# A change to a kernel

A Trainium2 kernel in Tile. Each change is traced through the code before it is run; then its result is given, and at the end why.

## The inputs

From the reference program:

~~~python
D_MODEL = 2048
BATCH = 1
SEQ = 256
DEPTH = 2
NSA_HEADS = 8
NSA_KV_HEADS = 2
NSA_HEAD_DIM = 64
NSA_GROUP = NSA_HEADS // NSA_KV_HEADS
NSA_WIDTH = NSA_HEADS * NSA_HEAD_DIM
NSA_KV_WIDTH = NSA_KV_HEADS * NSA_HEAD_DIM
CMP_LEN = 32
CMP_STRIDE = 16
CMP_HIDDEN = 256
SLC_BLOCK = 64
SLC_TOPK = 16
WINDOW = 512
Q_BLOCK = 128
ROPE_THETA = 500000.0
ROPE_DIMS = NSA_HEAD_DIM // 4
S5_WIDTH = 512
S5_GROUP_CH = 16
S5_GROUPS = S5_WIDTH // S5_GROUP_CH
S5_STATE = 64
GDN_HEADS = 8
GDN_HEAD_DIM = 128
GDN_WIDTH = GDN_HEADS * GDN_HEAD_DIM
GDN_CONV = 4
GDN_CHUNK = 64
MIX_WIDTH = NSA_WIDTH + S5_WIDTH + GDN_WIDTH
D_FF = 5504
FFN_CONV = 3
EPS = 1e-6
NEG_BIG = -1e30
IN_SPLITS = (NSA_WIDTH,) + (NSA_KV_WIDTH,) * 6 + (3 * NSA_HEADS, S5_WIDTH, 3 * GDN_WIDTH, GDN_WIDTH, GDN_HEADS, GDN_HEADS)
IN_COLS = sum(IN_SPLITS)
kernel_name = 'hymba_nsa_s5_gdn_convffn'
~~~

The reference program's inputs, by name, type and shape:

~~~text
x: float32 [1, 256, 2048]
attn_norm: float32 [2, 2048]
w_in: float32 [2, 2048, 5928]
nsa_q_norm: float32 [2, 64]
nsa_kc_norm: float32 [2, 64]
nsa_ks_norm: float32 [2, 64]
nsa_kw_norm: float32 [2, 64]
cmp_pe: float32 [2, 32, 64]
cmp_k_w1: float32 [2, 32, 64, 256]
cmp_k_w2: float32 [2, 256, 64]
cmp_v_w1: float32 [2, 32, 64, 256]
cmp_v_w2: float32 [2, 256, 64]
nsa_out_norm: float32 [2, 512]
s5_lam_re: float32 [2, 32, 64]
s5_lam_im: float32 [2, 32, 64]
s5_log_dt: float32 [2, 32]
s5_b_re: float32 [2, 32, 64, 16]
s5_b_im: float32 [2, 32, 64, 16]
s5_c_re: float32 [2, 32, 16, 64]
s5_c_im: float32 [2, 32, 16, 64]
s5_d: float32 [2, 512]
s5_w_glu: float32 [2, 512, 512]
s5_out_norm: float32 [2, 512]
gdn_conv: float32 [2, 4, 3072]
gdn_a_log: float32 [2, 8]
gdn_dt_bias: float32 [2, 8]
gdn_norm: float32 [2, 128]
w_out: float32 [2, 2048, 2048]
ffn_norm: float32 [2, 2048]
ffn_w_in: float32 [2, 2048, 11008]
ffn_conv: float32 [2, 3, 11008]
ffn_conv_b: float32 [2, 11008]
ffn_w_out: float32 [2, 5504, 2048]
~~~

## The kernel

This version passes the check below. Parts that the changes do not touch are left out, as marked.

~~~python
import numpy as np
import concourse.bass as bass
import concourse.tile as tile
from concourse import mybir
F32 = mybir.dt.float32
F32R = mybir.dt.float32r
BF16 = mybir.dt.bfloat16
AF = mybir.ActivationFunctionType
OP = mybir.AluOpType
AX = mybir.AxisListType
PSUM = bass.MemoryType.PSUM
DEPTH = 2
D = 2048
T = 256
KT = D // 128
FF = 5504
NF = FF // 128
EPS = 1e-6
# ... lines 19 to 25 stand in the diff
LEVELS = (32, 64, 128)
C_Q, C_KC, C_VC, C_KS, C_VS, C_KW, C_VW = 0, 512, 640, 768, 896, 1024, 1152
C_NG, C_U, C_QKV, C_Z, C_A, C_B = 1280, 1304, 1816, 4888, 5912, 5920
def _cut(kts, n):
    kts = list(kts)
    m = -(-len(kts) // n)
    q, r = divmod(len(kts), m)
    out, at = [], 0
    for i in range(m):
# ... lines 35 to 38 left out
def _gemm_parts(kts):
    return _cut(kts, 8)
def _weights():
    u = []
    for i, (a, b) in enumerate(XS_KT):
        u.append((("xs", i), (b - a) * 296))
    def cols(*keys):
        for c in keys:
            for i, p in enumerate(_gemm_parts(range(KT))):
# ... lines 48 to 63 stand in the diff
        for c in range(16):
            for i, p in enumerate(_gemm_parts(ks)):
                u.append((("wo", o, c, i), len(p) * 128))
    for hf, fs in enumerate(HALVES):
        for f in fs:
            for s in "gu":
                for i, p in enumerate(_gemm_parts(range(KT))):
                    u.append((("f" + s, f, i), len(p) * 128))
        for c in range(16):
            for i, p in enumerate(_gemm_parts(fs)):
                u.append((("fo", hf, c, i), len(p) * 128))
    off, at = {}, 0
# ... lines 76 to 79 left out
def _pack_weights(inp, l, off, total):
    out = np.empty(total, np.float32)
    def put(key, a):
        o, n = off[key]
        out[o:o + 128 * n].reshape(128, n)[...] = a.reshape(128, n)
    w = inp["w_in"][l].reshape(KT, 128, -1).transpose(1, 0, 2)
    xs = np.r_[C_VS:C_VS + 128, C_VW:C_VW + 128, C_NG:C_NG + 24, C_A:C_A + 8, C_B:C_B + 8]
    for i, (a, b) in enumerate(XS_KT):
        put(("xs", i), w[:, a:b, xs])
    heads = np.arange(64)
    def cols(key, idx, src, kts):
        for i, p in enumerate(_gemm_parts(kts)):
            put(key + (i,), src[:, p][:, :, idx])
    r = np.arange(128)
    for nm, c in (("kc", C_KC), ("vc", C_VC), ("ks", C_KS), ("kw", C_KW)):
        cols((nm,), slice(c, c + 128), w, range(KT))
    for g in range(4):
        cols(("q", g), np.r_[C_Q + 64 * g + heads, C_Q + 64 * (4 + g) + heads], w, range(KT))
        cols(("u", g), slice(C_U + 128 * g, C_U + 128 * g + 128), w, range(KT))
# ... lines 99 to 108 stand in the diff
    for c in range(2):
        for i in range(8):
            put(("z", c, i), w[:, 2 * i:2 * i + 2, C_Z + 512 * c:C_Z + 512 * c + 512])
    wo = inp["w_out"][l]
    perm = np.concatenate([np.r_[64 * g + heads, 64 * (4 + g) + heads] for g in range(4)] + [np.arange(512, D)])
    wo = wo[perm].reshape(KT, 128, D).transpose(1, 0, 2)
    for o, ks in enumerate(OUT_KT):
        for c in range(16):
            cols(("wo", o, c), slice(128 * c, 128 * c + 128), wo, ks)
    wi = inp["ffn_w_in"][l].reshape(KT, 128, 2 * FF).transpose(1, 0, 2)
    wf = inp["ffn_w_out"][l].reshape(NF, 128, D).transpose(1, 0, 2)
    for hf, fs in enumerate(HALVES):
        for f in fs:
            cols(("fg", f), slice(128 * f, 128 * f + 128), wi, range(KT))
            cols(("fu", f), slice(FF + 128 * f, FF + 128 * f + 128), wi, range(KT))
        for c in range(16):
            cols(("fo", hf, c), slice(128 * c, 128 * c + 128), wf, fs)
    return out
def _place(items):
    off, at = {}, 0
# ... lines 129 to 131 left out
    return off, np.ascontiguousarray(np.concatenate([a for _, a in items], axis=1), dtype=np.float32)
def _constants():
    f = np.float32
    p = np.arange(128)
    col, row = p[None, :], p[:, None]
    it = []
    it.append(("ident", np.eye(128, dtype=f)))
    it.append(("mgt", (row > col).astype(f)))
    it.append(("mle", (row <= col).astype(f)))
    it.append(("ones", np.ones((128, 128), f)))
    it.append(("blk2", (row // 64 == np.arange(2)[None, :]).astype(f) / f(64)))
    perm = np.zeros((128, 128), f)
    for b in (0, 64):
        for d in range(8):
            perm[b + d + 8, b + d] = -1
            perm[b + d, b + d + 8] = 1
    it.append(("perm", perm))
    half = 8
    inv = (f(500000.0) ** (-np.arange(half, dtype=f) / f(half))).astype(f)
    def rope(pos):
        ang = pos.astype(f)[None, :] * inv[:, None]
        c, s = np.ones((128, len(pos)), f), np.zeros((128, len(pos)), f)
        for b in (0, 64):
            for o in (0, 8):
                c[b + o:b + o + 8] = np.cos(ang)
                s[b + o:b + o + 8] = np.sin(ang)
        return c, s
    c, s = rope(np.arange(T))
    it += [("rc", c), ("rs", s)]
    c, s = rope(16 * np.arange(16) + 16)
    it += [("kcc", c), ("kcs", s)]
    n = np.arange(16)
# ... lines 164 to 173 stand in the diff
    it.append(("eyeb", np.broadcast_to(np.eye(BASE, dtype=f).reshape(1, -1), (128, BASE * BASE))))
    it.append(("mneg", np.where(col > row, NEG, 0).astype(f)))
    it.append(("mhalf", np.full((128, 16), -0.5, f)))
    it.append(("phalf", np.full((128, 4), 0.5, f)))
    it.append(("euler", np.full((128, 16), np.e, f)))
    return _place(it)
def _params(inp, l):
    def colsof(a, n):
        return a.reshape(n, 128).T
    def rowsof(a):
        return np.broadcast_to(a.reshape(1, -1), (128, a.size))
    def twice(a):
        return np.concatenate([a, a]).reshape(128, 1)
    it = [("an", colsof(inp["attn_norm"][l], 16))]
    for nm in ("q", "kc", "ks", "kw"):
        it.append(("g" + nm, twice(inp[f"nsa_{nm}_norm"][l])))
    it.append(("gno", inp["nsa_out_norm"][l].reshape(2, 4, 64).transpose(0, 2, 1).reshape(128, 4)))
    it.append(("gso", colsof(inp["s5_out_norm"][l], 4)))
    it.append(("sd", colsof(inp["s5_d"][l], 4)))
    it.append(("gcv", inp["gdn_conv"][l].reshape(4, 24, 128).transpose(2, 1, 0).reshape(128, 96)))
    it.append(("alog", rowsof(inp["gdn_a_log"][l])))
    it.append(("dtb", rowsof(inp["gdn_dt_bias"][l])))
    it.append(("gdnn", rowsof(inp["gdn_norm"][l])))
    ft = [("fn", colsof(inp["ffn_norm"][l], 16))]
    ft.append(("fcv", inp["ffn_conv"][l].reshape(3, 86, 128).transpose(2, 1, 0).reshape(128, 258)))
    ft.append(("fcb", colsof(inp["ffn_conv_b"][l], 86)))
    def state(a):
        return a.reshape(16, 2, 64).transpose(1, 2, 0).reshape(128, 16)
    it.append(("lre", state(inp["s5_lam_re"][l])))
    it.append(("lim", state(inp["s5_lam_im"][l])))
    it.append(("ldt", state(np.broadcast_to(inp["s5_log_dt"][l][:, None], (32, 64)))))
    it.append(("pe", inp["cmp_pe"][l].reshape(2, 16, 64).transpose(0, 2, 1).reshape(128, 16)))
    for nm in "kv":
        it.append((f"w2{nm}", inp[f"cmp_{nm}_w2"][l].reshape(2, 128, 64).transpose(1, 0, 2).reshape(128, 128)))
    off, out = {}, {}
    for nm, items in (("parm", it), ("parf", ft)):
        o, out[nm] = _place(items)
        off.update({k: (nm,) + v for k, v in o.items()})
    return off, out
def _s5_mats(inp, l):
    out = np.zeros((4, 2, 64, 16, 2, 16), np.float32)
    for i, nm in enumerate(("b_re", "b_im", "c_re", "c_im")):
        a = inp["s5_" + nm][l]
        a = a.transpose(1, 0, 2) if i < 2 else a.transpose(2, 0, 1)
        a = a.reshape(64, 16, 2, 16)
        for gp in range(2):
            out[i, gp, :, :, gp] = a[:, :, gp]
    return np.ascontiguousarray(out.reshape(4, 128, 512).transpose(1, 0, 2))
class _K:
# ... lines 223 to 226 left out
    def c(self, name):
        a, b = self.coff[name]
        return self.cst[:, a:b]
    def p(self, name, j=None, n=1):
        which, a, b = self.poff[name]
        par = getattr(self, which)
        return par[:, a:b] if j is None else par[:, a + j:a + j + n]
# ... lines 234 to 236 left out
    def mm(self, out, lhsT, rhs, start=True, stop=True):
        self.nc.tensor.matmul(out, lhsT, rhs, start=start, stop=stop)
    def mps(self, tag="m"):
        return self.psm.tile([128, 512], F32, name="mps" + tag, tag=tag, bufs=1 if tag == "m" else 2)
# ... lines 241 to 244 left out
        ps = self.mps("h")
# ... lines 246 to 250 left out
        nc.gpsimd.tensor_tensor(r, t, self.c("mhalf")[:, 0:2], OP.pow)
        return t, r
    def spread(self, r):
        ps = self.mps("h")
# ... lines 255 to 260 left out
    def load(self, key):
        o, n = self.woff[key]
        w = self.ap[f"w{self.l}"]
        raw = self.wp.tile([128, 1024], F32, name="raw", tag="raw", bufs=3)
        self.nc.sync.dma_start(raw[:, :n], bass.AP(tensor=w.tensor, offset=o, ap=[[n, 128], [1, n]]))
        return raw, n
    def weight(self, key):
        raw, n = self.load(key)
# ... lines 269 to 272 left out
    def product(self, key, kts, xh, xl):
        ps = self.psg.tile([128, 512], F32, name="gps", tag="g")[:, 0:256]
        parts = _gemm_parts(kts)
        n, i = len(list(kts)), 0
        for j, part in enumerate(parts):
            hi, lo = self.weight(key + (j,))
            for m, k in enumerate(part):
                h, o = hi[:, 128 * m:128 * m + 128], lo[:, 128 * m:128 * m + 128]
                self.mm(ps, h, xh[k], start=(i == 0), stop=False)
                self.mm(ps, h, xl[k], start=False, stop=False)
                self.mm(ps, o, xh[k], start=False, stop=(i == n - 1))
                i += 1
        return ps
    def product_tok(self, units, xh, xl, n, after=lambda i: None):
        ps = [self.psg.tile([128, 512], F32, name="gps", tag="g")[:, 0:n] for _ in range(2)]
        for i, (key, a, b) in enumerate(units):
            hi, lo = self.weight(key)
            for k in range(a, b):
                h, o = hi[:, (k - a) * n:(k - a + 1) * n], lo[:, (k - a) * n:(k - a + 1) * n]
                for t in range(2):
                    s = slice(128 * t, 128 * t + 128)
                    self.mm(ps[t], xh[k][:, s], h, start=(k == 0), stop=False)
                    self.mm(ps[t], xh[k][:, s], o, start=False, stop=False)
                    self.mm(ps[t], xl[k][:, s], h, start=False, stop=(k == KT - 1))
            after(i)
        return ps
    def xparts(self, gain):
        nc = self.nc
        xh, xl = [], []
# ... lines 302 to 308 left out
    def slot(self, name, dt=F32):
        return self.kp.tile([128, T], dt, name=name, tag="slot")
# ... lines 311 to 317 left out
        s = self.xp.tile([128, T], F32, name="sq", tag="sq", bufs=1)
# ... lines 319 to 333 left out
    def norm(self, acc):
        t, r = self.tokstat(acc, 1.0 / D, EPS)
        ps = self.spread(r)
        R = self.xp.tile([128, T], F32, name="R", tag="R", bufs=1)
        self.nc.scalar.activation(out=R, in_=ps[:, 0:256], func=AF.Copy)
        return t, r, R
    def conv(self, ps, R, tap, n, bias, pool, name):
# ... lines 341 to 345 left out
        if bias is None:
            nc.scalar.activation(out=a, in_=p, func=AF.Identity, scale=tap(n - 1))
        else:
            nc.scalar.activation(out=a, in_=p, func=AF.Identity, scale=tap(n - 1), bias=bias)
# ... lines 350 to 352 left out
    def ffn(self, last):
        nc, tc = self.nc, self.tc
        xh, xl = self.xparts("fn")
        _, _, R = self.norm(self.acc)
        with tc.tile_pool(name="ffn", bufs=2, reuse_waits="tile") as fp, \
                tc.tile_pool(name="ffg", bufs=23, reuse_waits="tile") as gp:
            for hf, fs in enumerate(HALVES):
                gh, gl = {}, {}
                for f in fs:
                    out = []
                    for s, j in (("g", f), ("u", NF + f)):
                        ps = self.product(("f" + s, f), range(KT), xh, xl)
                        out.append(self.conv(ps, R, lambda i: self.p("fcv", 3 * j + i), 3,
                                             self.p("fcb", j), fp, "cva" + s))
                    sg = fp.tile([128, T], F32, name="sg", tag="sg")
                    nc.scalar.activation(out=sg, in_=out[0], func=AF.Silu)
                    g = fp.tile([128, T], F32, name="gg", tag="gg")
# ... lines 370 to 375 left out
                for c in range(16):
                    ps = self.product(("fo", hf, c), fs, gh, gl)
# ... lines 378 to 380 left out
    def out_proj(self, o, xh, xl):
        nc = self.nc
        if o:
            self.acc = self.squares()
        for c in range(16):
            ps = self.product(("wo", o, c), OUT_KT[o], xh, xl)
            nc.vector.tensor_tensor(self.x[c], ps, self.x[c], OP.add)
            if o:
                self.add_square(self.acc, c)
    def later(self, *fs):
        self.queue.extend(fs)
    def step(self, n=1):
        for _ in range(min(n, len(self.queue))):
            self.queue.pop(0)()
    def pool(self, name, bufs, side="left", **k):
        p = self.tc.tile_pool(name=name, bufs=bufs, side=side, reuse_waits="tile", **k)
        return p, p.__enter__()
    def close(self, p):
        p.__exit__(None, None, None)
    def mixers(self, xh, xl, kept):
        nc, tc = self.nc, self.tc
        mx = self.mx
        self.queue = []
        self.er, self.r, self.R = self.norm(self.acc)
        self.og = mx.tile([128, 2, 1024], F32, name="og")
        self.so = mx.tile([128, 4, T], F32, name="so")
        self.vns = mx.tile([128, 2, 256], F32, name="vns")
        self.gates = mx.tile([128, 2, 24], F32, name="gates")
        self.gg = mx.tile([128, 2, 8], F32, name="gg_")
        self.beta = mx.tile([128, 2, 8], F32, name="beta")
# ... lines 411 to 461 stand in the diff
                if k < 4:
                    self.split_to(mh[k], ml[k], self.no[:, k, :])
                elif k < 8:
                    self.split_to(mh[k], ml[k], self.so[:, k - 4, :])
                else:
                    pt = self.psg.tile([128, 512], F32, name="gps", tag="g")[:, 0:256]
                    for a in range(2):
# ... lines 469 to 477 stand in the diff
        self.close(gdn)
    def small_columns(self, ps):
        nc = self.nc
        lg = self.small([2, 40], "lg")
        for a in range(2):
            r = self.r[:, a:a + 1]
            nc.scalar.activation(out=self.vns[:, a, :], in_=ps[a][:, 0:256], func=AF.Identity, scale=r)
            nc.vector.tensor_scalar(lg[:, a, :], ps[a][:, 256:296], r, None, OP.mult)
        th = self.small([2, 24], "th")
        nc.scalar.activation(out=th, in_=lg[:, :, 0:24], func=AF.Tanh, scale=0.5)
        nc.vector.tensor_scalar(self.gates, th, 0.5, 0.5, OP.mult, OP.add)
        tb = self.small([2, 8], "tb")
        nc.scalar.activation(out=tb, in_=lg[:, :, 32:40], func=AF.Tanh, scale=0.5)
        nc.vector.tensor_scalar(self.beta, tb, 0.5, 0.5, OP.mult, OP.add)
        xa = self.small([2, 8], "xa")
        dtb = self.p("dtb").rearrange("p (o h) -> p o h", o=1).to_broadcast([128, 2, 8])
# ... lines 494 to 498 left out
        nc.gpsimd.tensor_tensor(e, eu, na, OP.pow)
# ... lines 500 to 512 left out
        nc.gpsimd.tensor_tensor(ea, self.c("euler")[:, 0:8], self.p("alog"), OP.pow)
        eab = ea.rearrange("p (o h) -> p o h", o=1).to_broadcast([128, 2, 8])
        nc.vector.scalar_tensor_tensor(self.gg, s, -1.0, eab, OP.mult, OP.mult)
    def windows(self, nm, raw):
        nc = self.nc
        t2 = self.ns.tile([128, 2, T], F32, name="t2" + nm)
        for kv in range(2):
            src = raw[64 * kv:64 * kv + 64, :]
            nc.gpsimd.dma_start(t2[0:64, kv, 0:240], src[:, 0:240])
            nc.gpsimd.dma_start(t2[64:128, kv, 0:240], src[:, 16:256])
            nc.vector.tensor_copy(t2[:, kv, 240:256], self.p("pe"))
        setattr(self, "t2" + nm, t2)
# ... lines 525 to 578 stand in the diff
        a = pool.tile(shape, F32, name=name + "a")
        nc.scalar.activation(out=x, in_=src, func=AF.Copy)
        nc.scalar.activation(out=a, in_=src, func=AF.Square)
        nc.vector.tensor_scalar(a, a, 0.044715, 1.0, OP.mult, OP.add)
        nc.vector.tensor_tensor(a, a, x, OP.mult)
        nc.scalar.activation(out=a, in_=a, func=AF.Tanh, scale=float(np.sqrt(2.0 / np.pi)))
        flat = out if len(out.shape) == 2 else out.rearrange("p a b -> p (a b)")
        nc.vector.scalar_tensor_tensor(flat, a, 1.0, x, OP.add, OP.mult)
    def rope(self, x, n, pool):
        nc = self.nc
        for j in range(0, n, 2):
            rp = self.mps("h")
            self.mm(rp, self.c("perm"), x[:, j:j + 2, :].rearrange("p a t -> p (a t)"))
            t = pool.tile([128, 2, T], F32, name="rt", tag="rt", bufs=2)
            bc = lambda a: a.rearrange("p (o t) -> p o t", o=1).to_broadcast([128, 2, T])
            nc.vector.tensor_tensor(t, rp.rearrange("p (a t) -> p a t", a=2), bc(self.c("rs")), OP.mult)
            nc.gpsimd.tensor_tensor(x[:, j:j + 2, :], x[:, j:j + 2, :], bc(self.c("rc")), OP.mult)
            nc.vector.tensor_tensor(x[:, j:j + 2, :], x[:, j:j + 2, :], t, OP.add)
    def nsa_keys(self, ks, kw):
        nc = self.nc
        self.kk = kk = self.ns.tile([128, 2, T], F32, name="kk")
        st = self.mps("h")
        for j, k in enumerate((ks, kw)):
            sq = self.slot("ksq")
            nc.scalar.activation(out=sq, in_=k, func=AF.Square)
            for a in range(2):
                self.mm(st[:, 4 * j + 2 * a:4 * j + 2 * a + 2], sq[:, 128 * a:128 * a + 128], self.c("blk2"))
        f = self.ns.tile([128, 2, 2, 2], F32, name="kf")
        ff = f.rearrange("p j a k -> p (j a k)")
        nc.vector.tensor_scalar(ff, st[:, 0:8], EPS, None, OP.add)
        nc.gpsimd.tensor_tensor(ff, ff, self.c("mhalf")[:, 0:8], OP.pow)
        fp = self.mps("h")
        for j in range(2):
            for a in range(2):
                o = 256 * j + 128 * a
                for kv in range(2):
                    self.mm(fp[64 * kv:64 * kv + 64, o:o + 128], f[:, j, a, kv:kv + 1].to_broadcast([128, 64]),
                            self.c("ident"))
        for j, (k, g) in enumerate(((ks, "gks"), (kw, "gkw"))):
            nc.vector.scalar_tensor_tensor(kk[:, j, :], k, self.p(g), fp[:, 256 * j:256 * j + 256], OP.mult, OP.mult)
        self.rope(kk, 2, self.ns)
    def nsa_queries_begin(self):
        self.qg = self.ns.tile([128, 4, T], F32, name="qg")
        self.qr = self.qg
        self.qst = self.small([2, 4, 2], "qst")
    def nsa_query(self, g, ps):
        nc = self.nc
        sq = self.slot("qsq")
        nc.scalar.activation(out=sq, in_=ps, func=AF.Square)
        nc.scalar.activation(out=self.qg[:, g, :], in_=ps, func=AF.Identity, scale=self.p("gq"))
        st = self.mps("h")
        for a in range(2):
            self.mm(st[:, 2 * a:2 * a + 2], sq[:, 128 * a:128 * a + 128], self.c("blk2"))
        nc.vector.tensor_copy(self.qst[:, :, g, :], st[:, 0:4].rearrange("p (a k) -> p a k", a=2))
    def nsa_attend(self):
        nc, ns = self.nc, self.ns
        self.rope(self.qg, 4, ns)
        sc = self.small([2, 4, 2], "qsc")
        q16 = lambda t: t.rearrange("p a g k -> p (a g k)")
        eq = self.small([2], "eq")
        nc.vector.tensor_scalar(eq, self.er, EPS, None, OP.mult)
        for a in range(2):
            v = lambda t: t[:, a].rearrange("p g k -> p (g k)")
            nc.vector.tensor_scalar(v(sc), v(self.qst), eq[:, a:a + 1], None, OP.add)
        nc.gpsimd.tensor_tensor(q16(sc), q16(sc), self.c("mhalf"), OP.pow)
        nc.vector.tensor_scalar(q16(sc), q16(sc), 0.125, None, OP.mult)
        cs = [self.mps("h")[:, 0:128].rearrange("p (a g n) -> p a g n", a=2, g=4) for _ in range(2)]
        for kv in range(2):
            r = slice(64 * kv, 64 * kv + 64)
            for a in range(2):
                for g in range(4):
                    self.mm(cs[kv][:, a, g, 0:15], self.qr[r, g, 128 * a:128 * a + 128], self.kcm[r, 0:15])
        pc = ns.tile([128, 2, 8, 15], F32, name="pc")
        for a in range(2):
            big = [128, 8, 15]
            up = lambda t: t.rearrange("p (h o) -> p h o", o=1).to_broadcast(big)
            msk = lambda nm: self.c(nm)[:, 16 * a:16 * a + 15].rearrange("p (o n) -> p o n", o=1).to_broadcast(big)
            w = pc[:, a]
            for kv in range(2):
                nc.vector.tensor_tensor(w[:, 4 * kv:4 * kv + 4], cs[kv][:, a, :, 0:15],
                                        sc[:, a, :, kv:kv + 1].to_broadcast([128, 4, 15]), OP.mult)
            nc.vector.tensor_tensor(w, w, msk("cadd"), OP.add)
            m = self.small([8], "cm")
            nc.vector.tensor_reduce(m, w, AX.X, OP.max)
            nc.vector.tensor_tensor(w, w, up(m), OP.subtract)
            nc.scalar.activation(out=w, in_=w, func=AF.Exp)
            nc.vector.tensor_tensor(w, w, msk("cmul"), OP.mult)
            nc.vector.tensor_reduce(m, w, AX.X, OP.add)
            nc.vector.tensor_scalar(m, m, 1e-30, None, OP.max)
            nc.vector.reciprocal(m, m)
# ... lines 669 to 676 stand in the diff
            for kv in range(2):
                ct = self.mps("s")
                for g in range(4):
                    nc.tensor.transpose(ct[0:15, 128 * g:128 * g + 128], pc[:, a, 4 * kv + g, :], self.c("ident"))
                t = ns.tile([128, 512], F32, name="pt", tag="pt", bufs=3)
                nc.scalar.activation(out=t[0:15, :], in_=ct[0:15, :], func=AF.Copy)
                cts.append(t)
            for r, t in zip(halves, cts):
                self.mm(O[r, :], self.vcm[0:15, r], t[0:15, :], start=True, stop=False)
            P = []
            for kv, r in enumerate(halves):
                for g in range(4):
                    sp = self.mps("h")
                    s = sp[:, 0:2 * nk].rearrange("p (b k) -> p b k", b=2)
                    self.mm(s, self.qr[r, g, 128 * a:128 * a + 128], self.kk[r, :, 0:nk], start=True, stop=False)
                    self.mm(s[:, :, 128 * a:128 * a + 128], self.identb,
                            self.mnegb.rearrange("p (o k) -> p o k", o=1).to_broadcast([128, 2, 128]),
                            start=False, stop=True)
                    scal = sc[:, a, g, kv:kv + 1]
# ... lines 696 to 698 left out
                    p = ns.tile([128, 2, T], F32, name="pp", tag="pp", bufs=8)
                    ls = self.small([2], "ls")
                    for b in range(2):
                        nc.scalar.activation(out=p[:, b, 0:nk], in_=s[:, b, :], func=AF.Exp, scale=scal,
                                             bias=mx[:, b:b + 1], accum_out=ls[:, b:b + 1])
                    nc.vector.reciprocal(ls, ls)
                    h = 4 * kv + g
# ... lines 706 to 709 left out
            for b in range(2):
                for kt in range(a + 1):
                    pts = []
                    for kv in range(2):
                        tp = self.mps("s")
                        for g in range(4):
                            nc.tensor.transpose(tp[:, 128 * g:128 * g + 128],
                                                P[4 * kv + g][:, b, 128 * kt:128 * kt + 128], self.c("ident"))
                        t = ns.tile([128, 512], F32, name="pt", tag="pt", bufs=3)
                        if kv:
                            nc.vector.tensor_copy(t, tp)
                        else:
                            nc.scalar.activation(out=t, in_=tp, func=AF.Copy)
                        pts.append(t)
                    for kv, r in enumerate(halves):
                        self.mm(O[r, :], self.vns[:, kt, 128 * b + 64 * kv:128 * b + 64 * kv + 64], pts[kv],
                                start=False, stop=(b == 1 and kt == a))
            sq = ns.tile([128, 512], F32, name="osq", tag="rt", bufs=2)
            nc.scalar.activation(out=sq, in_=O, func=AF.Square)
            nc.vector.tensor_tensor(sq[:, 0:256], sq[:, 0:256], sq[:, 256:512], OP.add)
            nc.vector.tensor_tensor(sq[:, 0:128], sq[:, 0:128], sq[:, 128:256], OP.add)
            st = self.mps("s")
            self.mm(st[:, 0:1], sq[:, 0:128], self.c("ones")[:, 0:1])
            f = self.small([1], "of")
            nc.vector.tensor_scalar(f, st[:, 0:1], 1.0 / 512, EPS, OP.mult, OP.add)
            nc.gpsimd.tensor_tensor(f, f, self.c("mhalf")[:, 0:1], OP.pow)
            fp = self.mps("s")
            self.mm(fp[:, 0:128], f.to_broadcast([128, 128]), self.c("ident"))
            fs = ns.tile([128, 128], F32, name="ofs", tag="ofs", bufs=2)
            nc.scalar.activation(out=fs, in_=fp[:, 0:128], func=AF.Copy)
# ... lines 740 to 742 left out
    def s5t(self, dt=F32):
        return self.s5.tile([128, 512], dt, name="s5tmp", tag="s5tmp", bufs=4)
    def s5_tables(self):
        nc = self.nc
        s5 = self.s5
# ... lines 748 to 755 left out
        st = lambda n: self.sm.tile([128, 16], F32, name="s5" + n, tag="s5" + n, bufs=1)
# ... lines 757 to 814 left out
        pc, pq = cs, sn
        n = 1
        t2 = st("t2")
        while n < SCAN:
            m = 512 // n if n > 32 else 16
            for a in range(0, 16, m):
                b = a + m
                t_ = self.s5t()[:, 0:m * n].rearrange("p (q t) -> p q t", q=m)
                C, S = tb[:, 0, a:b, 0:n], tb[:, 1, a:b, 0:n]
# ... lines 824 to 838 left out
            pc, pq = nc_, ns_
# ... lines 840 to 842 left out
    def s5_tile(self, ct):
        xs = {}
        for q in range(4):
            self.later(lambda q=q: xs.__setitem__(q, self.s5_pair(ct, q)))
        self.later(lambda: self.s5_out(ct, xs))
    def s5_pair(self, ct, q):
        nc, s5 = self.nc, self.s5
# ... lines 850 to 866 left out
        for c in range(NS):
# ... lines 868 to 870 left out
            if c < NS - 1:
# ... lines 872 to 874 left out
                pc, pq = self.pend[0][:, pr:pr + 1], self.pend[1][:, pr:pr + 1]
# ... lines 876 to 887 left out
    def s5_out(self, ct, xs):
        nc, s5 = self.nc, self.s5
# ... lines 890 to 902 left out
    def s5_finish(self):
        nc, s5 = self.nc, self.s5
        gh, gl, w = [], [], []
        st = {}
        def parts():
            for ct in range(4):
                ho = s5.tile([128, 512], F32R, name="tX", tag="tX", bufs=5)
                h, o = ho[:, 0:256], ho[:, 256:512]
                self.split_to(h, o, self.so[:, ct, :])
                gh.append(h)
                gl.append(o)
        def gate(ct):
            if ct == 0:
                w.extend(self.weight(("glu", i)) for i in range(2))
                st["acc"] = s5.tile([128, T], F32, name="s5acc")
            acc = st["acc"]
            ps = self.mps()[:, 0:256]
            for k in range(4):
                o = 512 * (k % 2) + 128 * ct
                hi, lo = w[k // 2][0][:, o:o + 128], w[k // 2][1][:, o:o + 128]
                self.mm(ps, hi, gh[k], start=(k == 0), stop=False)
                self.mm(ps, hi, gl[k], start=False, stop=False)
                self.mm(ps, lo, gh[k], start=False, stop=(k == 3))
            t = s5.tile([128, T], F32, name="s5t", tag="s5y")
            nc.scalar.activation(out=t, in_=ps, func=AF.Tanh, scale=0.25)
            y = self.so[:, ct, :]
            nc.vector.scalar_tensor_tensor(y, t, 1.0, y, OP.add, OP.mult)
            if ct == 0:
                nc.scalar.activation(out=acc, in_=y, func=AF.Square)
            else:
                q = s5.tile([128, T], F32, name="s5q", tag="s5a")
                nc.scalar.activation(out=q, in_=y, func=AF.Square)
                nc.gpsimd.tensor_tensor(acc, acc, q, OP.add)
        def norm():
            _, r = self.tokstat(st["acc"], 1.0 / 512, 16 * EPS)
            fp = self.spread(r)
            for ct in range(4):
                y = self.so[:, ct, :]
                nc.vector.scalar_tensor_tensor(y, y, self.p("gso", ct), fp[:, 0:256], OP.mult, OP.mult)
        self.later(parts, lambda: [gate(ct) for ct in range(4)], norm)
# ... lines 943 to 955 left out
    def gdn_head(self, h):
# ... lines 957 to 962 left out
        g1, g2 = self.gg[:, 0, h:h + 1], self.gg[:, 1, h:h + 1]
# ... lines 964 to 981 left out
        S = self.small([2], "gS")
        for a, p_ in enumerate((pa, pb)):
            j = gd.tile([128, 128], F32, name="junk", tag="junk", bufs=1)
            nc.vector.scalar_tensor_tensor(j, p_[:, 0:128], 1.0, self.c("ident"), OP.mult, OP.mult,
                                           accum_out=S[:, a:a + 1])
# ... lines 987 to 999 left out
        vp = self.mps("h")
        for a in range(2):
            nc.tensor.transpose(vp[:, 128 * a:128 * a + 128], self.vt[:, 128 * a:128 * a + 128], self.c("ident"))
        for a in range(2):
            nc.scalar.activation(out=self.vb[:, e, a, :], in_=vp[:, 128 * a:128 * a + 128], func=AF.Identity,
                                 scale=sk[:, a:a + 1])
        qs = self.slot("qs")
        nc.scalar.activation(out=qs, in_=kq[1], func=AF.Square)
        sp = self.mps("h")
# ... lines 1009 to 1013 left out
    def gdn_solve(self, h0):
        nc, gd = self.nc, self.gd
        nq, vb, fe = self.nq, self.vb, self.fe
        ident = self.c("ident")
        diag = bass.AP(tensor=nq.tensor, offset=nq.offset, ap=[nq.ap[0], [768, 2], [512, 2], [1, 128]])
        tl = lambda n: gd.tile([128, 512], F32, name=n, tag=n)
        at = lambda t, j: t[:, 128 * j:128 * j + 128]
# ... lines 1021 to 1083 left out
        nc.gpsimd.tensor_tensor(f, f, self.c("mhalf")[:, 0:4], OP.pow)
# ... lines 1085 to 1089 left out
    def gdn_gate(self, c, ps):
        nc, gd = self.nc, self.gd
        gn = self.p("gdnn").rearrange("p (o d) -> p o d", o=1).to_broadcast([128, 4, 128])
        for a in range(2):
            zr = self.zr[:, a:a + 1]
            t = gd.tile([128, 512], F32, name="zt", tag="gw", bufs=1)
            nc.scalar.activation(out=t, in_=ps[a], func=AF.Tanh, scale=zr)
            nc.vector.scalar_tensor_tensor(t, t, 1.0, ps[a], OP.add, OP.mult)
            nc.vector.scalar_tensor_tensor(self.og[:, a, 512 * c:512 * c + 512].rearrange("p (h d) -> p h d", h=4),
                                           t.rearrange("p (h d) -> p h d", h=4), zr, gn, OP.mult, OP.mult)
    def run(self):
        nc, tc = self.nc, self.tc
        pool = lambda name, bufs, **k: tc.tile_pool(name=name, bufs=bufs, **k)
        with pool("const", 1) as cp, pool("par", 1) as self.pp, pool("w", 3) as self.wp, \
# ... lines 1104 to 1108 left out
            kept = self.ap["x"]
# ... lines 1110 to 1115 left out
            nc.vector.tensor_copy(self.identb, self.c("ident"))
            nc.vector.tensor_copy(self.mnegb, self.c("mneg"))
            parts = self.xparts("an")
# ... lines 1119 to 1124 left out
            for l in range(self.depth):
# ... lines 1126 to 1136 left out
                else:
                    kept = dr.tile([128, KT, T], F32, name=f"kept{l}")
                    for k in range(KT):
                        nc.sync.dma_start(kept[:, k, :], self.x[k])
                    parts = self.xparts("an")
    def residual(self, src):
        self.x = [self.slot("x") for k in range(KT)]
        for k in range(KT):
            self.nc.sync.dma_start(self.x[k], src[:, k, :])
    def params(self, name):
        a = self.ap[f"{name}{self.l}"]
        t = self.pp.tile([128, a.shape[1]], F32, name=name, tag=name)
        self.nc.scalar.dma_start(t, a)
        return t
def _arrays(inputs, depth=DEPTH):
    inp = {k: np.asarray(v) for k, v in inputs.items()}
# ... lines 1153 to 1174 left out
~~~

## The check

Each version is built for the chip and then run in the instruction-level simulator with its race detector on. The run must end, and the outputs must be finite and agree with the reference within bounds. A version can fail by a data race, a semaphore race, a deadlock, NaN or inf, wrong values, a read of memory that it has not written, or a refusal by the build. The simulator fills memory that was never written with NaN and refuses most reads of bytes that still belong to an earlier tile. Tile gives a tile its slot at its first write; tiles of one tag take their slots in the order in which the code first writes them, while other ready work may be reordered; a deadlock over slots is found when the kernel is built.

## Change 1, to the kernel above

~~~diff
--- before.py
+++ after.py
@@ -19,7 +19,9 @@
 NEG = -1e30
 HALVES = (range(0, 22), range(22, 43))
 XS_KT = ((0, 3), (3, 6), (6, 9), (9, 12), (12, 14), (14, 16))
-OUT_KT = (list(range(14)), [14, 15])
+OUT_KT = (list(range(4, 14)), [14, 15, 0, 1, 2, 3])
+ORDER = ("xs u0 u1 u2 u3 S( h0 z0 h1 g0 h2 h3 g2 z1 h4 h5 g4 S) N( kc vc ks kw key h6 cmp h7 g6 q0 q1 q2 q3 att a0 a1 "
+         "res p0 o0 p1 o1 N)").split()
 SCAN = 128
 NS = T // SCAN
 BASE = 16
@@ -48,16 +50,19 @@
                 u.append((c + (i,), len(p) * 128))
     def head(h):
         cols(("gq", h), ("gk", h), ("gv", h))
-    cols(("kc",), ("vc",), ("ks",), ("kw",), *[("q", g) for g in range(4)])
-    for s in "kv":
-        for i in range(4):
-            u.append((("w1" + s, i), 4 * 256))
-    cols(*[("u", i) for i in range(4)])
-    for c in range(2):
-        for i in range(8):
-            u.append((("z", c, i), 2 * 512))
-    for h in range(8):
-        cols(("gq", h), ("gk", h), ("gv", h))
+    for t in ORDER:
+        if t[0] == "h" and t[1:].isdigit():
+            head(int(t[1:]))
+        elif t[0] in "qu" and t[1:].isdigit():
+            cols((t[0], int(t[1:])))
+        elif t in ("kc", "vc", "ks", "kw"):
+            cols((t,))
+        elif t[0] == "z":
+            for i in range(8):
+                u.append((("z", int(t[1:]), i), 2 * 512))
+        elif t == "cmp":
+            for i in range(8):
+                u.append((("w1", i), 4 * 256))
     for i in range(2):
         u.append((("glu", i), 2 * 512))
     for o, ks in enumerate(OUT_KT):
@@ -99,10 +104,9 @@
     for h in range(8):
         for j, nm in enumerate(("gq", "gk", "gv")):
             cols((nm, h), C_QKV + 1024 * j + 128 * h + r, w, range(KT))
-    for s in "kv":
-        a = inp[f"cmp_{s}_w1"][l].reshape(2, 16, 64, 256).transpose(0, 2, 1, 3).reshape(128, 16, 256)
-        for i in range(4):
-            put(("w1" + s, i), a[:, 4 * i:4 * i + 4])
+    for i in range(8):
+        put(("w1", i), np.concatenate([inp[f"cmp_{s}_w1"][l].reshape(2, 16, 64, 256)[:, i + o].reshape(128, 256)
+                                       for s in "kv" for o in (0, 8)], axis=1))
     a = inp["s5_w_glu"][l].reshape(4, 128, 512).transpose(1, 0, 2)
     for i in range(2):
         put(("glu", i), a[:, 2 * i:2 * i + 2])
@@ -164,10 +168,9 @@
     ok = np.stack([(16 * n[None, :] + 31 <= row + 128 * b) & (n[None, :] < 15) for b in range(2)], 1)
     it.append(("cmul", ok.astype(f).reshape(128, 32)))
     it.append(("cadd", np.where(ok, 0, NEG).astype(f).reshape(128, 32)))
-    sel = np.zeros((128, 32), f)
-    sel[:32] = np.eye(32)
+    sel = np.eye(32, dtype=f)
     sel[31] = 1
-    it.append(("sel", sel))
+    it.append(("sel", np.kron(np.eye(2, dtype=f), np.tile(sel, (2, 1)))))
     for s_ in LEVELS:
         m = (row // s_ == col // s_) & (row % s_ < s_ // 2) & (col % s_ >= s_ // 2)
         it.append((f"lv{s_}T", m.T.astype(f)))
@@ -411,51 +414,31 @@
         self.zr = mx.tile([128, 2], F32, name="zr")
         self.no = mx.tile([128, 4, T], F32, name="no")
         gdn, self.gd = self.pool("gdn", 2)
-        nsa, self.ns = self.pool("nsa", 1, "right")
         nc.vector.tensor_scalar(self.zr, self.r, 0.5, None, OP.mult)
-        ps = self.product_tok([(("xs", i), a, b) for i, (a, b) in enumerate(XS_KT)], xh, xl, 296)
-        self.small_columns(ps)
-        raw = {}
-        for nm in ("kc", "vc", "ks", "kw"):
+        raw, open_ = {}, {}
+        mh, ml = {}, {}
+        ticks = [0.0, 0.0]
+        def tick():
+            ticks[0] += ticks[1]
+            while ticks[0] >= 1:
+                ticks[0] -= 1
+                self.step()
+        def key(nm):
             ps = self.product((nm,), range(KT), xh, xl)
             raw[nm] = self.slot("nraw")
             nc.vector.tensor_tensor(raw[nm], ps, self.R, OP.mult)
             if nm in ("kc", "vc"):
                 self.windows(nm, raw[nm])
-        self.nsa_keys(raw["ks"], raw["kw"])
-        self.nsa_queries_begin()
-        for g in range(4):
-            ps = self.product(("q", g), range(KT), xh, xl)
-            self.nsa_query(g, ps)
-        self.compress()
-        self.nsa_attend()
-        self.uT = [self.slot("uT") for i in range(4)]
-        for i in range(4):
-            ps = self.product(("u", i), range(KT), xh, xl)
-            nc.vector.tensor_tensor(self.uT[i], ps, self.R, OP.mult)
-        for c in range(2):
-            ps = self.product_tok([(("z", c, i), 2 * i, 2 * i + 2) for i in range(8)], xh, xl, 512)
-            self.gdn_gate(c, ps)
-        self.close(nsa)
-        s5, self.s5 = self.pool("s5", 1, "right")
-        self.s5_tables()
-        for i in range(4):
-            self.s5_tile(i)
-        self.s5_finish()
-        per = -(-len(self.queue) // 22)
-        for h in range(8):
+        def head(h):
             for j, nm in enumerate(("gq", "gk", "gv")):
                 ps = self.product((nm, h), range(KT), xh, xl)
                 self.gdn_conv(h, j, ps)
-                self.step(per)
+                tick()
             self.gdn_head(h)
-            if h % 2:
-                self.gdn_solve(h - 1)
-        self.step(len(self.queue))
-        self.close(s5)
-        self.residual(kept)
-        self.parf = self.params("parf")
-        mh, ml = {}, {}
+        def gate(c):
+            ps = self.product_tok([(("z", c, i), 2 * i, 2 * i + 2) for i in range(8)], xh, xl, 512,
+                                  lambda i: tick() if i % 2 else None)
+            self.gdn_gate(c, ps)
         def parts(ks):
             for k in ks:
                 mh[k], ml[k] = self.slot("mh", F32R), self.slot("ml", F32R)
@@ -469,9 +452,65 @@
                         nc.tensor.transpose(pt[:, 128 * a:128 * a + 128],
                                             self.og[:, a, 128 * (k - 8):128 * (k - 8) + 128], self.c("ident"))
                     self.split_to(mh[k], ml[k], pt)
-        for o, ks in enumerate(OUT_KT):
-            parts(ks)
-            self.out_proj(o, mh, ml)
+        n = 0
+        for t in ORDER[ORDER.index("S("):ORDER.index("S)")]:
+            n += 4 if t[0] == "z" else 3 if t[0] == "h" else 1 if t[0] in "qk" or t == "vc" else 0
+        for t in ORDER:
+            a, d = t[0], t[1:]
+            if t == "xs":
+                ps = self.product_tok([(("xs", i), a, b) for i, (a, b) in enumerate(XS_KT)], xh, xl, 296)
+                self.small_columns(ps)
+            elif a == "u":
+                if d == "0":
+                    self.uT = [self.slot("uT") for i in range(4)]
+                ps = self.product(("u", int(d)), range(KT), xh, xl)
+                nc.vector.tensor_tensor(self.uT[int(d)], ps, self.R, OP.mult)
+            elif t == "S(":
+                s5, self.s5 = self.pool("s5", 1, "right")
+                self.s5_tables()
+                for i in range(4):
+                    self.s5_tile(i)
+                self.s5_finish()
+                ticks[1] = len(self.queue) / n + 1e-9
+            elif t == "S)":
+                self.step(len(self.queue))
+                self.close(s5)
+            elif t == "N(":
+                nsa, self.ns = self.pool("nsa", 1, "right")
+            elif t == "N)":
+                self.close(nsa)
+            elif t in ("kc", "vc", "ks", "kw"):
+                key(t)
+                tick()
+            elif t == "key":
+                self.nsa_keys(raw["ks"], raw["kw"])
+            elif a == "h":
+                head(int(d))
+            elif a == "g":
+                self.gdn_solve(int(d))
+            elif a == "z":
+                gate(int(d))
+            elif a == "q":
+                if d == "0":
+                    self.nsa_queries_begin()
+                ps = self.product(("q", int(d)), range(KT), xh, xl)
+                self.nsa_query(int(d), ps)
+                tick()
+            elif t == "cmp":
+                self.compress()
+            elif t == "att":
+                self.nsa_attend()
+            elif t == "a0":
+                self.nsa_half(0)
+            elif t == "a1":
+                self.nsa_half(1)
+            elif t == "res":
+                self.residual(kept)
+                self.parf = self.params("parf")
+            elif a == "p":
+                parts(OUT_KT[int(d)])
+            elif a == "o":
+                self.out_proj(int(d), mh, ml)
         self.tap("no", self.no)
         self.tap("so", self.so)
         self.tap("og", self.og)
@@ -525,54 +564,51 @@
     def compress(self):
         nc, tc = self.nc, self.tc
         hp = self.mps("s")
-        for j, s in enumerate("kv"):
-            t2 = getattr(self, "t2" + s + "c").rearrange("p k (n i) -> p (k n) i", i=16)
-            for q in range(4):
-                w, _ = self.load(("w1" + s, q))
-                for i in range(4):
-                    ii = 4 * q + i
-                    self.mm(hp[0:32, 256 * j:256 * j + 256], t2[:, :, ii], w[:, 256 * i:256 * i + 256],
-                            start=(ii == 0), stop=(ii == 15))
-        if True:
-            hs = self.ns.tile([128, 512], F32, name="hs", tag="rt", bufs=2)[0:32]
-            nc.scalar.activation(out=hs, in_=hp[0:32, :], func=AF.Copy)
-            ht = self.mps("s")
+        t2 = [getattr(self, f"t2{s}c").rearrange("p k (n i) -> p (k n) i", i=16) for s in "kv"]
+        for q in range(8):
+            w, _ = self.load(("w1", q))
             for j in range(4):
-                self.mm(ht[:, 32 * j:32 * j + 32], hs[:, 128 * j:128 * j + 128], self.c("sel")[0:32, :])
-            g = self.ns.tile([128, 4, 32], F32, name="cg")
-            self.gelu2(g, ht[:, 0:128], self.ns, "cg", [128, 128])
-            kp = self.mps("s")
-            for kv in range(2):
-                for f in range(2):
-                    self.mm(kp[64 * kv:64 * kv + 64, 0:15], self.p("w2k", 64 * f, 64), g[:, f, 16 * kv:16 * kv + 15],
-                            start=(f == 0), stop=(f == 1))
-            vp = self.mps("s")
-            for kv in range(2):
-                for f in range(2):
-                    self.mm(vp[0:15, 64 * kv:64 * kv + 64], g[:, 2 + f, 16 * kv:16 * kv + 15], self.p("w2v", 64 * f, 64),
-                            start=(f == 0), stop=(f == 1))
-            self.vcm = self.ns.tile([128, 128], F32, name="vcm")
-            nc.vector.tensor_scalar(self.vcm[0:15, :], vp[0:15, 0:128], 0.5, None, OP.mult)
-            kc = self.ns.tile([128, 16], F32, name="kcm")
-            sq = self.ns.tile([128, 16], F32, name="kcsq")
-            nc.scalar.activation(out=kc[:, 0:15], in_=kp[:, 0:15], func=AF.Copy, scale=0.5)
-            nc.scalar.activation(out=sq[:, 0:15], in_=kp[:, 0:15], func=AF.Square, scale=0.5)
-            sp = self.mps("s")
-            self.mm(sp[0:15, 0:2], sq[:, 0:15], self.c("blk2"))
-            f = self.ns.tile([128, 2], F32, name="kcf")
-            nc.vector.tensor_scalar(f[0:15], sp[0:15, 0:2], EPS, None, OP.add)
-            nc.gpsimd.tensor_tensor(f[0:15], f[0:15], self.c("mhalf")[0:15, 0:2], OP.pow)
-            fp = self.mps("s")
-            for kv in range(2):
-                self.mm(fp[64 * kv:64 * kv + 64, 0:15], f[0:15, kv:kv + 1].to_broadcast([15, 64]),
-                        self.c("ident")[0:15, 0:15])
-            nc.vector.scalar_tensor_tensor(kc[:, 0:15], kc[:, 0:15], self.p("gkc"), fp[:, 0:15], OP.mult, OP.mult)
-            self.kcm = self.ns.tile([128, 16], F32, name="kcr")
-            rp = self.mps("s")
-            self.mm(rp[:, 0:15], self.c("perm"), kc[:, 0:15])
-            nc.vector.tensor_tensor(sq[:, 0:15], rp[:, 0:15], self.c("kcs")[:, 0:15], OP.mult)
-            nc.vector.tensor_tensor(kc[:, 0:15], kc[:, 0:15], self.c("kcc")[:, 0:15], OP.mult)
-            nc.vector.tensor_tensor(self.kcm[:, 0:15], kc[:, 0:15], sq[:, 0:15], OP.add)
+                self.mm(hp[32 * j:32 * j + 32, 0:256], t2[j // 2][:, :, q + 8 * (j % 2)], w[:, 256 * j:256 * j + 256],
+                        start=(q == 0), stop=(q == 7))
+        hs = self.ns.tile([128, 512], F32, name="hs", tag="rt", bufs=2)[:, 0:256]
+        nc.scalar.activation(out=hs, in_=hp[:, 0:256], func=AF.Copy)
+        ht = self.mps("s")
+        for f in range(2):
+            self.mm(ht[:, 64 * f:64 * f + 64], hs[:, 128 * f:128 * f + 128], self.c("sel"))
+        g = self.ns.tile([128, 4, 32], F32, name="cg")
+        self.gelu2(g, ht[:, 0:128], self.ns, "cg", [128, 128])
+        kp = self.mps("s")
+        for kv in range(2):
+            for f in range(2):
+                self.mm(kp[64 * kv:64 * kv + 64, 0:15], self.p("w2k", 64 * f, 64), g[:, 2 * f, 16 * kv:16 * kv + 15],
+                        start=(f == 0), stop=(f == 1))
+        vp = self.mps("s")
+        for kv in range(2):
+            for f in range(2):
+                self.mm(vp[0:15, 64 * kv:64 * kv + 64], g[:, 2 * f + 1, 16 * kv:16 * kv + 15], self.p("w2v", 64 * f, 64),
+                        start=(f == 0), stop=(f == 1))
+        self.vcm = self.ns.tile([128, 128], F32, name="vcm")
+        nc.vector.tensor_scalar(self.vcm[0:15, :], vp[0:15, 0:128], 0.5, None, OP.mult)
+        kc = self.ns.tile([128, 16], F32, name="kcm")
+        sq = self.ns.tile([128, 16], F32, name="kcsq")
+        nc.scalar.activation(out=kc[:, 0:15], in_=kp[:, 0:15], func=AF.Copy, scale=0.5)
+        nc.scalar.activation(out=sq[:, 0:15], in_=kp[:, 0:15], func=AF.Square, scale=0.5)
+        sp = self.mps("s")
+        self.mm(sp[0:15, 0:2], sq[:, 0:15], self.c("blk2"))
+        f = self.ns.tile([128, 2], F32, name="kcf")
+        nc.vector.tensor_scalar(f[0:15], sp[0:15, 0:2], EPS, None, OP.add)
+        nc.gpsimd.tensor_tensor(f[0:15], f[0:15], self.c("mhalf")[0:15, 0:2], OP.pow)
+        fp = self.mps("s")
+        for kv in range(2):
+            self.mm(fp[64 * kv:64 * kv + 64, 0:15], f[0:15, kv:kv + 1].to_broadcast([15, 64]),
+                    self.c("ident")[0:15, 0:15])
+        nc.vector.scalar_tensor_tensor(kc[:, 0:15], kc[:, 0:15], self.p("gkc"), fp[:, 0:15], OP.mult, OP.mult)
+        self.kcm = self.ns.tile([128, 16], F32, name="kcr")
+        rp = self.mps("s")
+        self.mm(rp[:, 0:15], self.c("perm"), kc[:, 0:15])
+        nc.vector.tensor_tensor(sq[:, 0:15], rp[:, 0:15], self.c("kcs")[:, 0:15], OP.mult)
+        nc.vector.tensor_tensor(kc[:, 0:15], kc[:, 0:15], self.c("kcc")[:, 0:15], OP.mult)
+        nc.vector.tensor_tensor(self.kcm[:, 0:15], kc[:, 0:15], sq[:, 0:15], OP.add)
     def gelu2(self, out, src, pool, name, shape):
         nc = self.nc
         x = pool.tile(shape, F32, name=name + "x")
@@ -669,8 +705,11 @@
             gt = self.gates[:, a, :].rearrange("p (h b) -> p h b", b=3)[:, :, 0]
             nc.vector.tensor_tensor(m, m, gt, OP.mult)
             nc.vector.tensor_tensor(w, w, up(m), OP.mult)
+        self.qsc, self.pc = sc, pc
+    def nsa_half(self, a):
+        nc, ns, sc, pc = self.nc, self.ns, self.qsc, self.pc
         halves = [slice(0, 64), slice(64, 128)]
-        for a in range(2):
+        if True:
             nk = 128 * (a + 1)
             O = self.mps()
             cts = []
~~~

### Trace

1. The hunks, in order.
- `OUT_KT` is regrouped to sizes 10 and 6, and `ORDER` lists the phases.
- `_weights` lays the blob out by `ORDER`; keys `("w1", i)`, 8 × 1024 columns.
- `_pack_weights` packs `("w1", i)` as four 256-column blocks: k/i, k/i+8, v/i, v/i+8.
- `sel` grows from [128,32] to [128,64].
- `mixers` runs S5 first (pool `s5`, right), then NSA (pool `nsa`, right), kept open through `out_proj`. Touches tags `slot`, `raw`, PSUM tags `g`, `m`, `h`, `s`, and `self.og`.
- `compress` writes four PSUM quadrants of `hp`; new indices into `g`.
- `nsa_half(a)` is split out of `nsa_attend`; new names `self.qsc`, `self.pc`.

2. Are all weight keys present? Every loaded key (`xs`, `u`, `z`, `gq/gk/gv`, `kc..kw`, `q`, `w1`, `glu`, `wo`, `fg`, `fu`, `fo`) is appended. `"g0"` and `"key"` match no branch in `_weights`, correctly. Offsets are looked up by key, and pack and load both use `OUT_KT`. For o=0 `_cut` gives parts 5+5, for o=1 one part of 6 (768 columns, within `raw` [128,1024]). Closed.

3. Dispatch in `mixers`. `"att"`, `"a0"`, `"a1"` are compared by `t`; `"kc"` is caught before `"key"`; `"cmp"` and `"res"` fall through to their own branches. `n` = 6 heads × 3 + 2 gates × 4 = 26. The queue holds 4×5+3 = 23 items, so 23/26 per tick; the `+ 1e-9` lets the 26th tick pop item 23 (`norm`) during h5. After `S)` the ticks call `step()` on an empty queue, where `min(n, len(self.queue))` is 0.

4. `compress` arithmetic. Trip q=0: j=0 uses `t2[0][:, :, 0]` with block k/0 into partitions 0:32; j=1 index 8, block k/8, partitions 32:64; j=3 uses `t2[1][:, :, 8]` into 96:128. Trip q=7: indices 7 and 15. All 16 indices are covered for k and v. The packed block `[:, i + o].reshape(128, 256)` has rows (half, d), matching the old transpose.

5. Do four open groups in one bank clear each other? Each issues `start=(q == 0)`, in its own 32-partition quadrant with M=32. The Trainium skill, PSUM — Partial Sum Buffer, states that a first matmul clears bits only over the bank × quadrants it writes and that groups in different quadrants are independent. All four use K=128, so no row tiles differ. Output start partition 96 is among the column positions 0/32/64/96 that the Trainium skill, TensorE: Matmul & The Clock Gate, allows, provided the output's start partition is the column tile, which it is. `hp[:, 0:256]` is fully written before the ScalarE copy reads it.

6. The `sel` product. `np.tile(sel, (2, 1))` is 64×32, the kron is 128×64: rows 0:64 map to columns 0:32 (k), rows 64:128 to 32:64 (v), summing the two index halves. `sel[31] = 1` adds the position row from both halves, the full `pe` term. `ht` columns are then f0k, f0v, f1k, f1v, so `g[:, 2 * f]` is k and `g[:, 2 * f + 1]` is v. The matmuls write columns 0:64 and 64:128, each a complete group; `gelu2` reads 0:128. Values agree with the old layout.

7. The gate against the solve on `og`. `gdn_gate(c)` writes `og[:, a, 512c:512c+512]` without reading it, so the solve must come later. Old order: both gates, then solves. New order: z0, g0 (heads 0,1), g2 (heads 2,3), z1, g4, g6. Heads 0–3 lie in columns 0:512, gated by z0 before g0; heads 4–7 by z1 before g4. The solve's access to `og` is left out, but either half is gated first. Placing z0 between h0 and h1 uses tag `gw` and PSUM `g`; `gdn_conv` is not printed, so any sharing of `gw` with head state cannot be checked.

8. Readers in `parts`. p0 takes k=4..7 from `self.so` (finished at `S)`, pool `mx`) and k=8..13 from heads 0–5 of `og`. p1 takes heads 6, 7 (g6 precedes) and `self.no`, written in a0 and a1. `self.uT` comes before `s5_tables`; `gates`, `vns`, `gg` come from `xs`, first in `ORDER`. `kcm`, `vcm`, `kk` exist before `att`. All writers precede.

9. Does the `slot` tag run short? At p0: 16 `x` + 20 `mh/ml` = 36, where the old o=0 held 16+28 = 44. At p1: 16+12. Longer lives elsewhere: `uT` (4) through S5, and `raw` ks/kw end at `key`, before h6. `uT[0..3]` are written in creation order. The `bufs` of `slot` is left out; the peak does not grow.

10. PSUM tag `m` with `bufs=1`. In the printed lines it serves `gate(ct)` in S5 and `O` in `nsa_half`; these no longer overlap at all, and each user finishes inside one call. Tag `h` (2 slots): `cs` is consumed inside `nsa_attend`. z products hold two `g` tiles while ticks run S5 steps; the printed S5 steps use `mps`, not `psg`. The S5 `gate` step loads `glu` through `weight`; item 22 falls at tick 25, in h5 after `gdn_conv`, outside any product. Inside z1 (ticks 17–20) run items 15–17, pairs and an out step, whose bodies are left out.

11. `self.qsc` is a `small` tile read through a0 and a1, issued directly after `att`. The instruction stream equals the old loop, so its rotation is unchanged.

12. Space. `s5` and `nsa` remain exclusive on the right side, each beside `gdn` as before. New: `nsa` is still open when `params("parf")` is written, [128, 360] fp32 = 1440 B in pool `par`, and `sel` adds 128 B. The total cannot be formed. Pool closing order (`nsa`, then `gdn`) is on separate sides.

13. Weighing. No fault follows from the printed lines. The remaining risks, in rank: a build refusal for SBUF space or for the partition-96 output; a slot deadlock from the new interleaving in unprinted code; a value error from shared `gdn` tags. The riskiest new access is the four-quadrant accumulation into `hp`, closed by `hp[32 * j:32 * j + 32, 0:256]` with `start=(q == 0)`. The forecast is a pass.

Verdict before the run: it passes the check (chance of passing: 66 in 100).

### Result

The version passed the check.

## Why change 1 passed

A near version failed with a data race:

~~~text
PsumBankConflict: PSUM bank conflict (core 0): PE WRITE(mpss_4365) and the earlier PE WRITE(mpss_4365) both use PSUM bank 6, partitions 0-31, and nothing orders them: the earlier instruction is PE instruction #2079 and engine PE is only synchronized with PE instructions through #2077. PSUM collision: two Tensor Engine matmuls from different row tiles (stationary operands at SBUF partitions 0 and 64, tiling mode 64x128) write the same PSUM bank quadrant (partitions 0-127 and 0-127) without ordering. The PE array runs different row tiles of one tiling mode concurrently; on trn2 this is NRT error 1004 (PSUM_COLLISION) at 4 or more fp32 columns per matmul and silently wrong sums at 1-2 columns.
[cut]
~~~

From that version to this one:

~~~diff
--- before.py
+++ after.py
@@ -171,5 +171,5 @@
     sel = np.eye(32, dtype=f)
     sel[31] = 1
-    it.append(("sel", np.tile(sel, (4, 1))))
+    it.append(("sel", np.kron(np.eye(2, dtype=f), np.tile(sel, (2, 1)))))
     for s_ in LEVELS:
         m = (row // s_ == col // s_) & (row % s_ < s_ // 2) & (col % s_ >= s_ // 2)
@@ -574,8 +574,6 @@
         nc.scalar.activation(out=hs, in_=hp[:, 0:256], func=AF.Copy)
         ht = self.mps("s")
-        for j in range(4):
-            r = slice(64 * (j // 2), 64 * (j // 2) + 64)
-            o = 128 * (j % 2)
-            self.mm(ht[:, 32 * j:32 * j + 32], hs[r, o:o + 128], self.c("sel")[r, :])
+        for f in range(2):
+            self.mm(ht[:, 64 * f:64 * f + 64], hs[:, 128 * f:128 * f + 128], self.c("sel"))
         g = self.ns.tile([128, 4, 32], F32, name="cg")
         self.gelu2(g, ht[:, 0:128], self.ns, "cg", [128, 128])
@@ -583,10 +581,10 @@
         for kv in range(2):
             for f in range(2):
-                self.mm(kp[64 * kv:64 * kv + 64, 0:15], self.p("w2k", 64 * f, 64), g[:, f, 16 * kv:16 * kv + 15],
+                self.mm(kp[64 * kv:64 * kv + 64, 0:15], self.p("w2k", 64 * f, 64), g[:, 2 * f, 16 * kv:16 * kv + 15],
                         start=(f == 0), stop=(f == 1))
         vp = self.mps("s")
         for kv in range(2):
             for f in range(2):
-                self.mm(vp[0:15, 64 * kv:64 * kv + 64], g[:, 2 + f, 16 * kv:16 * kv + 15], self.p("w2v", 64 * f, 64),
+                self.mm(vp[0:15, 64 * kv:64 * kv + 64], g[:, 2 * f + 1, 16 * kv:16 * kv + 15], self.p("w2v", 64 * f, 64),
                         start=(f == 0), stop=(f == 1))
         self.vcm = self.ns.tile([128, 128], F32, name="vcm")
~~~

The place most open to a break was the step in `compress` that folds the four quadrant sums of `hp` into `ht`. The near version ran four matmuls on `hs[r, o:o + 128]`, with `r` = 0:64 for j = 0, 1 and 64:128 for j = 2, 3. Their stationary operands started at partitions 0 and 64, two row tiles, and all wrote the one tile `ht`, 32 fp32 columns each, on partitions 0-127. That matches the message: "stationary operands at SBUF partitions 0 and 64, tiling mode 64x128". The pair #2079 and its successor is likely j = 1 and j = 2.

The rule comes from the message and from the Trainium skill, PSUM — Partial Sum Buffer: different row tiles of one tiling mode may not write one bank quadrant at once, and software must order them. Disjoint columns do not help.

The passing line `self.mm(ht[:, 64 * f:64 * f + 64], hs[:, 128 * f:128 * f + 128], self.c("sel"))` contracts over all 128 partitions, so there is no second row tile. The block-diagonal `sel` (128×64, from `np.kron`) keeps k and v apart through zeros, and `g[:, 2 * f]` and `g[:, 2 * f + 1]` follow the new column order. The code before the change used `hs` rows 0:32 only, one row tile.

The trace in hindsight. Step 4 to 6 decided it: index coverage, independent quadrants in `hp`, and the `sel` layout. No conclusion is found false, but two comparisons with the old code are wrong. Step 10 says `gate(ct)` and `O` on tag `m` "no longer overlap", yet the old code closed `nsa` before it opened `s5`, so they did not overlap there either. Step 9 lists `uT` and `raw` ks/kw under longer lives, yet in the old code too `uT` lived through S5 and `raw` ks/kw ended at `nsa_keys`. Step 5 checked row tiles for `hp` ("All four use K=128"); step 6 checked values and groups of `ht` but not its row tiles, the spot where the near version failed, and step 13 named `hp` as riskiest instead. The count of 23 queue items in step 3 assumes that the left-out lines of `s5_tables` queue nothing. Steps 7, 9, 10 and 12 rested on left-out lines (`gdn_solve`, `gdn_conv`, the `bufs` of `slot`, S5 bodies, pool lines of `run`). The result settles the build doubts (space, output at partition 96, slot deadlock) and, in the simulator, the `gw` sharing. A chip run: not run.

To carry over. When a change regroups matmuls that write one PSUM tile, list the start partition and row count of each stationary operand: two row tiles of one tiling mode (such as 0:64 and 64:128) writing the same bank quadrant, when nothing orders them, collide even on disjoint columns.
